# A change to a kernel

A Trainium2 kernel in Tile for eight cores. Each change is traced through the code before it is run; then its result is given, and at the end why.

## The inputs

From the reference program:

~~~python
D_MODEL = 2048
BATCH = 1
SEQ = 256
DEPTH = 1
GRID_W = 64
CTX_LEN = 256
N_HEADS_ATTN = 16
HEAD_DIM = 64
D_ATTN = N_HEADS_ATTN * HEAD_DIM
D_MIX = D_MODEL
D_CONV = D_MIX - D_ATTN
N_CONV_GROUPS = 16
CONV_WIDTH = 3
WIN_H = 8
WIN_W = 16
ROW_BLOCK = 2
D_FF = 5632
ROPE_BASE = 10000.0
EPS = 1e-6
N_MOD = 9
SPLITS = (D_ATTN, 2 * D_ATTN, 3 * D_ATTN, 3 * D_ATTN + D_CONV, 3 * D_ATTN + 2 * D_CONV)
D_IN = 3 * D_ATTN + 3 * D_CONV
kernel_name = "hybrid_na_shortconv_macaron_dit_layer"
_drawn_inputs = setup_float32
def setup_float32(seed: int = 0) -> dict:
    key = jax.random.key(0)
    ks = jax.random.split(key, 24)
    f32 = jnp.float32
    L, D = DEPTH, D_MODEL
    def nrm(k, shape, s):
        return jax.random.normal(k, shape, f32) * s
    def gain(k, shape):
        return 1.0 + 0.05 * jax.random.normal(k, shape, f32)
    return {
        "x": nrm(ks[0], (BATCH, SEQ, D), 1.0),
        "c": nrm(ks[1], (BATCH, D), 1.0),
        "ctx": nrm(ks[2], (BATCH, CTX_LEN, D), 1.0),
        "c_ctx": nrm(ks[3], (D,), 1.0),
        "w_ada": nrm(ks[4], (L, D, N_MOD * D), 0.5 * D ** -0.5),
        "b_ada": nrm(ks[5], (L, N_MOD * D), 0.02),
        "ff1_norm": gain(ks[6], (L, D)),
        "ff1_w_in": nrm(ks[7], (L, D, 2 * D_FF), D ** -0.5),
        "ff1_w_out": nrm(ks[8], (L, D_FF, D), D_FF ** -0.5),
        "mix_norm": gain(ks[9], (L, D)),
        "w_in": nrm(ks[10], (L, D, D_IN), D ** -0.5),
        "q_norm": gain(ks[11], (L, HEAD_DIM)),
        "k_norm": gain(ks[12], (L, HEAD_DIM)),
        "rpb": nrm(ks[13], (L, N_HEADS_ATTN, 2 * WIN_H - 1, 2 * WIN_W - 1), 0.1),
        "conv_w": nrm(ks[14], (L, CONV_WIDTH, D_CONV), CONV_WIDTH ** -0.5),
        "conv_b": nrm(ks[15], (L, D_CONV), 0.02),
        "out_norm_attn": gain(ks[16], (L, D_ATTN)),
        "out_norm_conv": gain(ks[17], (L, D_CONV)),
        "w_out": nrm(ks[18], (L, D_MIX, D), D_MIX ** -0.5),
        "ff2_norm": gain(ks[19], (L, D)),
        "ff2_w_in": nrm(ks[20], (L, D, 2 * D_FF), D ** -0.5),
        "ff2_w_out": nrm(ks[21], (L, D_FF, D), D_FF ** -0.5),
    }
def setup_float32(seed=0):
    import zlib
    import numpy as np
    out = dict(_drawn_inputs(seed))
    spreads = {}
    factors = {'ff1_norm': 7.116,
     'mix_norm': 2.911,
     'q_norm': 8.0,
     'k_norm': 8.0,
     'rpb': 40.716,
     'conv_b': 64.0,
     'out_norm_attn': 25.79,
     'out_norm_conv': 25.75,
     'ff2_norm': 8.0}
    for name, (base, spread) in spreads.items():
        noise = np.random.default_rng([zlib.crc32(name.encode()), seed]).standard_normal(out[name].shape)
        drawn = base * np.exp(spread * noise) if base else spread * noise
        out[name] = __import__('jax').numpy.asarray(drawn.astype(out[name].dtype))
    for name, factor in factors.items():
        out[name] = (out[name] * factor).astype(out[name].dtype)
    return out
def setup_inputs():
    return {k: jnp.asarray(v).astype(jnp.bfloat16) for k, v in setup_float32(0).items()}
~~~

## The kernel

This version passes the check below. Parts that the changes do not touch are left out, as marked.

~~~python
import numpy as np
import ml_dtypes
import concourse.bass as bass
import concourse.tile as tile
from concourse import mybir
BF = mybir.dt.bfloat16
F32 = mybir.dt.float32
F16 = mybir.dt.float16
HS = 2.0 ** -6
ALU = mybir.AluOpType
ACT = mybir.ActivationFunctionType
AX = mybir.AxisListType
# ... lines 13 to 49 left out
def kernel(tc, ins, outs):
# ... lines 51 to 57 left out
    with (
        tc.sbuf_pool(name="cst", bufs=1) as cp,
        tc.sbuf_pool(name="wts", bufs=1) as wp,
# ... lines 61 to 63 left out
    ):
# ... lines 65 to 68 left out
        def PS(shape, dt=F32, bank=None):
            b = rot[nbank[0] % len(rot)] if bank is None else bank
            nbank[0] += bank is None
            return pp.tile(shape, dt, name=f"bank{b}", tag=f"bank{b}")
        hist = []
        DEPTH = [4]
        def bulk(out, in_, depth=None, after=None):
            depth = depth or DEPTH[0]
            i = nc.sync.dma_start(out=out, in_=in_)
            if len(hist) >= depth:
                tc.add_manual_dep(i.ins, hist[-depth].ins.name, SYNC, reason="throttle")
            if after is not None:
                tc.add_manual_dep(i.ins, after.ins.name, SYNC, reason="throttle")
            hist.append(i)
            return i
# ... lines 84 to 86 left out
        pid = nc.sync.partition_id()
# ... lines 88 to 100 left out
        wada = ins["w_ada"][0].rearrange("(p k) c -> p k c", k=16)
        ada_sb = {}
        ADA_SLOT = {1: "wq0", 0: "wq1", 4: "wm0", 3: "wm1", 2: "wm2", 5: "ada", 7: ("ffin9", "ffin11", "ffin13", "ffin15"), 6: ("ffin8", "ffin10", "ffin12", "ffin14"), 8: "ada"}
        def load_ada(j, after=None):
            if isinstance(ADA_SLOT[j], tuple):
                ada_sb[j] = [wp.tile([128, 4, 256], BF, name=f"ada{j}_{q}", tag=t) for q, t in enumerate(ADA_SLOT[j])]
                for q, t in enumerate(ada_sb[j]):
                    bulk(t[:], wada[:, q * 4:(q + 1) * 4, bass.ds(pid * 256 + j * 2048, 256)])
                return
            t = wp.tile([128, 16, 256], BF, name=f"ada{j}", tag=ADA_SLOT[j])
            for hf in range(2):
                bulk(t[:, hf * 8:(hf + 1) * 8, :], wada[:, hf * 8:(hf + 1) * 8, bass.ds(pid * 256 + j * 2048, 256)], after=after)
                after = None
            ada_sb[j] = t
        load_ada(1)
        for cc in range(2):
            nc.sync.dma_start(out=par[12 + 9 * cc:21 + 9 * cc, :], in_=bav[:, bass.ds(pid * 2 + cc, 1), :].rearrange("j c q -> j (c q)"))
        load_ada(0)
        def load_brow(j, tag):
            brow[j] = T([1, 256], BF, f"brow{j}", tag=tag)
            return nc.sync.dma_start(out=brow[j][:], in_=ins["b_ada"][:, bass.ds(pid * 256 + j * 2048, 256)])
# ... lines 122 to 129 left out
        def load_ffin(v, nm, ks, ts, after=None):
            for k in ks:
                t = wp.tile([128, 2, 704], BF, name=f"{nm}{k}", tag=f"ffin{k}")
                bulk(t[:], v[:, k, :, bass.ds(pid * 704, 704)], after=after)
                after = None
# ... lines 135 to 137 left out
        w1o = [wp.tile([128, 2, 2048], BF, name=f"w1o{i}", tag=f"wq{i}") for i in (2,)]
# ... lines 139 to 146 left out
        for nm, v in (("d", HS * HS * EPS), ("h", 64 * EPS), ("o", EPS)):
# ... lines 148 to 181 left out
        def norm_b(xT, i, t):
            t16 = t[:].bitcast(F16)
            for g in range(2):
                ps = PS([128, 8, 128], F16)
# ... lines 186 to 188 left out
                (nc.vector.tensor_copy if g else nc.scalar.copy)((xT[g][:, :, i * 128:(i + 1) * 128] if isinstance(xT, list) else xT[:, g * 8:(g + 1) * 8, i * 128:(i + 1) * 128]), ps[:])
# ... lines 190 to 199 left out
        pps = PS([128, 32], BF)
        nc.tensor.transpose(pps[:, :30], par[:30, :], ident[:30, :30])
        pt = T([128, 32], F32, "pt", pool=cp)
        nc.vector.tensor_copy(pt[:, :30], pps[:, :30])
        pb1 = T([128, 18], F32, "pb1", pool=cp)
        nc.vector.tensor_scalar(pb1[:], pt[:, 12:30], 1.0, None, ALU.add)
        def ada_mm(j, bank=None, hs=(0, 1), ps=None):
            ps = PS([128, 2, 2], F32, bank) if ps is None else ps
            for h in hs:
                for k in range(16):
                    nc.tensor.matmul(ps[:, h, :], lhsT=ada_sb[j][:, k, h * 128:(h + 1) * 128], rhs=csv[:, k, :], start=(k == 0), stop=(k == 15))
            return ps
        class AdaVec:
            def __init__(self, j, tags, nv=1):
                self.j, self.k, self.n = j, 0, nv
                self.acc = [T([128, 256], F32, f"acc{a}{j}", tag=tags[a]) for a in range(2)]
                self.out = [T([128, 256], F16, f"accx{a}") for a in range(2)]
            def step(self, n):
                for i in range(self.k, self.k + n):
                    k, v, a = (i, 0, i % 2) if self.n == 1 else (i // 2, i % 2, i % 2)
                    w = ada_sb[self.j]
                    w = w[k // 4][:, k % 4, :] if isinstance(w, list) else w[:, k, :]
                    c = csf[:, k, v:v + 1]
                    dst = self.out[a] if i >= 16 * self.n - 2 else self.acc[a]
                    if i < 2:
                        nc.vector.tensor_scalar(dst[:], w, c, None, ALU.mult)
# ... lines 226 to 233 stand in the diff
                    for v, outs in enumerate(sets):
                        for a, o in enumerate(outs):
                            nc.tensor.matmul(ps[:, h, v:v + c], lhsT=o[:, h * 128:(h + 1) * 128], rhs=ones[:, 0:c], start=(a == 0), stop=(a == len(outs) - 1))
                return ps
            def row(self, *a, **kw):
                return sum_row(self.j, [o[:] for o in self.out], *a, **kw)
        def sum_row(j, outs, name, dt, mul, tag=None, bank=None):
            ps = PS([128, 256], F32, bank)
            for a, o in enumerate(outs):
                nc.tensor.matmul(ps[:], lhsT=ones[:], rhs=o, start=(a == 0), stop=False)
            nc.tensor.matmul(ps[:], lhsT=ones[0:1, :], rhs=brow[j][:], start=False, stop=True)
            o = T([128, 256], dt, name, tag=tag)
            nc.scalar.activation(o[:], ps[:], ACT.Copy, scale=mul)
            return o
        class AdaProd(AdaVec):
            def __init__(self, j, tags, nv=1, pool=ap, outs=("tb1", "rbc")):
                self.j, self.k, self.n, self.sums = j, 0, nv, []
                self.m = 32 // len(tags) // 2
                self.pr = [T([128, self.m, 256], F16, f"pr{j}{a}", tag=t, pool=pool) for a, t in enumerate(tags)]
                self.out = [T([128, 256], F16, f"accy{a}", tag=outs[a]) for a in range(nv)]
            def step(self, n):
                for i in range(self.k, self.k + n):
                    (v, k), m = divmod(i, 16), self.m
                    w = ada_sb[self.j]
                    w = w[k // 4][:, k % 4, :] if isinstance(w, list) else w[:, k, :]
                    nc.scalar.activation(self.pr[k // m][:, k % m, :], w, ACT.Copy, scale=csf[:, k, v:v + 1])
                    if k % m == m - 1:
                        self.sums += [(v, k // m, h) for h in (4, 2, 1) if 2 * h <= m] + ([(v, k // m, 0)] if k >= m else [])
                self.k += n
            def add(self, n=1):
                for _ in range(min(n, len(self.sums))):
                    v, q, h = self.sums.pop(0)
                    p, o = self.pr[q], self.out[v]
                    if h == 0:
                        nc.vector.tensor_tensor(o[:], o[:], p[:, 0, :], ALU.add)
                    elif h == 1:
                        nc.vector.tensor_tensor(p[:, 0, :] if q else o[:], p[:, 0, :], p[:, 1, :], ALU.add)
                    else:
                        nc.vector.tensor_tensor(p[:, 0:h, :], p[:, 0:h, :], p[:, h:2 * h, :], ALU.add)
        def bias2(j, b=None):
            src = (pt[:, 12:30] if b is None else b[:]).rearrange("p (c j) -> p j c", c=2)[:, j]
            return src.unsqueeze(2).to_broadcast([128, 2, 2])
# ... lines 276 to 282 stand in the diff
            else:
                nc.vector.tensor_tensor(dst, t[:], g, ALU.mult)
        def ada_shift(j, dst, bank=None):
            ps = ada_mm(j, bank)
            return nc.vector.tensor_tensor(dst, ps[:], bias2(j), ALU.add)
        def ada_gate(j, dst, mul):
            ps = ada_mm(j)
            nc.vector.tensor_tensor(dst, ps[:], bias2(j), ALU.add)
            if mul != 1.0:
                nc.vector.tensor_scalar(dst, dst, mul, None, ALU.mult)
        def ag(out, in_, pat, stream=None, extra=()):
            pairs = [(out, in_, pat)] + list(extra)
            with tc.collective(replica_groups=GROUPS, shared_outs=[o for o, _, _ in pairs], sems=1, stream=stream) as cc:
                (recv,) = cc.sems
                n = 0
                for o, i, p in pairs:
                    n += cc.remote_dma_broadcast_einops(o, i, remote_sem=recv, repeat=p, sizes={"a": 4, "p": 16} if "(a p)" in p else None)
                cc.wait_inc(recv, n, acquire=[o for o, _, _ in pairs])
        def ag2(out, in_, out2, in2, mid=None):
            with tc.collective(replica_groups=GROUPS, shared_outs=[out, out2], sems=2) as cc:
                r0, r1 = cc.sems
                n0 = cc.remote_dma_broadcast_einops(out, in_, remote_sem=r0, repeat="R p f -> S p R f")
                if mid:
# ... lines 306 to 314 left out
        def keep_warm(n):
            ps = PS([128, 512], F32)
# ... lines 317 to 322 left out
        ada_scale(1, 0, m1s[:, :, 0:2])
# ... lines 324 to 343 left out
        def swiglu(dst, s, lo, hi):
            nc.vector.scalar_tensor_tensor(dst[0:64], lo, HS, s[0:64], ALU.mult, ALU.mult)
            if hi is not None:
                nc.vector.scalar_tensor_tensor(dst[64:128], hi, HS, s[64:128], ALU.mult, ALU.mult)
        nbank[0] = 0
        banks = [PS([128, 512], F32) for _ in range(6)]
# ... lines 350 to 352 left out
        load_ffin(w1v, "w1_", range(3, 8), w1, after=m1_here)
        ct = [T([128, 2048], BF, f"ct{i}", tag=f"rcv{i}") for i in range(2)]
        bulk(ct[0][:], ins["ctx"][0, 0:128, :])
        load_ffin(w1v, "w1_", range(8, 9), w1)
        bulk(ct[1][:], ins["ctx"][0, 128:256, :])
# ... lines 358 to 369 left out
        for qt in range(2):
            for h in range(2):
                for a in range(2):
                    off = h * 465 + (7 - (2 * qt + 1 - a)) * 31 + 15 - 63
                    src = bass.AP(rp[:].tensor, off, [[1, 64], [31, 4], [1, 64]])
# ... lines 375 to 377 left out
        nc.sync.dma_start(out=xs[:], in_=ins["x"][0].rearrange("(t p) c -> p t c", p=128)[:, :, bass.ds(pid * 256, 256)])
        nc.sync.dma_start(out=csd[:], in_=ins["ctx"][0].rearrange("(t p) c -> p t c", p=128)[:, :, bass.ds(pid * 256, 256)])
        load_ada(2)
        load_ada(3)
        load_ada(4)
        w1o = [wp.tile([128, 2, 2048], BF, name=f"w1o{i}", tag=f"wq{i}") for i in range(2)] + w1o
        for k in range(6):
            n = 128 if k < 5 else 64
            bulk(w1o[k // 2][:n, k % 2, :], ins["ff1_w_out"][0, k * 128:k * 128 + n, :])
        wo = wp.tile([128, 16, 256], BF, name="wo", tag="wo")
        wov = ins["w_out"][0].rearrange("(k p) c -> p k c", p=128)
        wmix = [wp.tile([128, 16, 2, 128], BF, name=f"wmix{i}", tag=f"wm{i}") for i in range(3)]
        wmv = ins["w_in"][0].rearrange("(k p) (s c) -> p k s c", p=128, s=6)
        load_ada(5)
        for hf in range(2):
            bulk(wo[:, hf * 8:(hf + 1) * 8, :], wov[:, hf * 8:(hf + 1) * 8, bass.ds(pid * 256, 256)])
        def load_mix(i, pieces=range(8), after=None):
            for p in pieces:
                k, s = p % 4 * 4, p // 4
                bulk(wmix[i][:, k:k + 4, s, :], wmv[:, k:k + 4, 2 * i + s, bass.ds(pid * 128, 128)], after=after)
                after = None
        load_mix(0)
        for k in range(16):
            if k in (10, 13):
# ... lines 402 to 406 left out
                if i == 1:
# ... lines 408 to 410 left out
                    a2.step(5)
# ... lines 412 to 424 left out
        a3 = AdaProd(3, ("tok0", "tok1"), 2)
        a2.step(5)
        a3.step(6)
        class FFIn:
            def __init__(self, w, h, n, nm):
                self.w, self.h, self.n, self.nm = w, h, n, nm
                ps = PS([128, n], F32)
# ... lines 432 to 435 left out
            def pair(self, i, dst, dst5):
                n = self.n
                ps = PS([128, 2, n], F32)
# ... lines 439 to 450 left out
        for i in range(5):
            ffc.pair(i, hidc[:, i, :], hidc[:, 5, :])
            if i == 1:
                ada_scale(4, 2, g2[:], HS)
            a3.step((10, 9, 7, 0, 0)[i])
            for _ in range((8, 8, 6, 0, 0)[i]):
                a2.step(1)
# ... lines 458 to 461 left out
        def mods_done():
            nc.vector.tensor_scalar(gate1[:], a2.cols()[:], 0.5 / HS, None, ALU.mult)
            nc.vector.scalar_tensor_tensor(gate1[:], bias2(2), 0.5 / HS, gate1[:], ALU.mult, ALU.add)
            nc.vector.tensor_tensor(s2[:], a3.cols()[:], bias2(3), ALU.add)
            shx.shift(s2[:, :, 0])
            shc.shift(s2[:, :, 1])
        t5, p5 = ada_sb[5], ada_sb[5][:].bitcast(F16)
# ... lines 469 to 473 left out
        load_ada(7)
        load_ada(6)
# ... lines 476 to 479 left out
        class FF2In:
            def __init__(self, w, h, n, nm):
                self.w, self.h, self.n, self.nm = w, h, n, nm
                self.ps0 = PS([128, n + 1], F32)
# ... lines 484 to 495 left out
            def pair(self, i, ks, ps=None):
                n = self.n
                ps = PS([128, 2, n + 1], F32) if ps is None else ps
# ... lines 499 to 515 left out
        def shard_T(src, nm):
            o = T([128, 2, 256], F32, nm)
            ps = PS([128, 2, 256], BF)
# ... lines 519 to 531 left out
        nc.vector.tensor_scalar(cgb[:, 0:1], pt[:, 7:8], 1.0 / HS, None, ALU.mult)
# ... lines 533 to 540 left out
        def ff1_out_part(hid, half, snd, Ss):
            for S in Ss:
                d = S * 2 + half
                ps = PS([128, 256], F32)
# ... lines 545 to 556 left out
        def stats_col(dst, srcs, n, bank=None, copy=None):
            m = n // 128
            ps = PS([128, m], F32, bank)
# ... lines 560 to 563 left out
        def rstd_cols(r8, m, nm):
            r = T([128, m], F32, f"rc{nm}")
            nc.vector.tensor_reduce(r[:], r8.rearrange("p r m -> p m r"), AX.X, ALU.add)
            rsqrt(r[:], r[:], HS * HS / D, HS * HS * EPS, [128, m], f"c{nm}")
# ... lines 568 to 573 left out
        def bcast_diags(dst, dg, bank=None):
            ps = PS([128, len(dg), 128], F32, bank)
# ... lines 576 to 581 left out
        class Share:
            def __init__(self, n, nm):
# ... lines 584 to 586 left out
                if nm == "c":
                    self.hf = [T([128, 8, n + 2], F16, f"full{nm}{h}", tag=("cnTa", "cnTb")[h]) for h in range(2)]
                    self.h = lambda k: self.hf[k % 2][:, k // 2, :]
# ... lines 590 to 602 left out
            def stats(self, copy=None, bank=None):
                return stats_col(self.col[:], [self.sq[:, 0, :], self.sq[:, 1, :]], self.n, bank, copy=copy)
            def ap(self, h=None):
                if h is None:
                    return self.full[:].rearrange("p r h f -> p r (h f)"), self.xb[:].rearrange("p h f -> p (h f)")
                return self.hf[h][:], self.xb[:, h, :]
# ... lines 609 to 611 left out
            nc.vector.tensor_tensor(bias[:, qt], bias[:, qt], mask.unsqueeze(1).to_broadcast([128, 2, 256]), ALU.add)
        GA = "R p f -> S p R f"
        A2 = "R p S f -> S p R f"
        x1 = xTs
        x1c = cTs
        shx = Share(256, "x")
        shc = Share(256, "c")
        rx = [T([128, 8, 256], F16, f"rcvx{h}", tag=f"rcv{h}") for h in range(2)]
        rc = [T([128, 8, 256], F16, f"rcvc{h}", tag=f"tok{h}") for h in range(2)]
        cx = tc.collective(replica_groups=GROUPS, sems=9,
                           shared_outs=[t[:] for t in rx + rc] + [shx.full[:], shx.r8[:], shc.hf[0][:], shc.hf[1][:], shc.r8[:]])
        cc = cx.__enter__()
        sm = cc.sems
        LO, HI = range(4), range(4, 8)
        last = [None]
        def send(hid, half, rcv, sem, mid={}):
            snd = T([128, 8, 256], F16, f"snd{half}")
            for S in range(8):
                last[0] = ff1_out_part(hid, half, snd, range(S, S + 1))
                if S in mid:
                    mid[S]()
            return cc.remote_dma_broadcast_einops(rcv[half][:], snd[:], remote_sem=sem, rearrange=A2)
        grow = []
# ... lines 635 to 641 stand in the diff
            a6.add(d)
        n = send(hidx, 0, rx, sm[0], {0: mods_done, 3: lambda: a67(1, 0), 4: lambda: a67(1, 0), 5: lambda: a67(1, 1), 6: lambda: a67(1, 1), 7: lambda: a67(1, 1)})
        cc.wait_inc(sm[0], n, acquire=[rx[0][:]])
        n = send(hidx, 1, rx, sm[1], {S: lambda: a67(1, 1) for S in range(8)})
        resid(x1[:, 0, :], rx[0], xTs[:, 0, :], gate1[:, 0, 0:1])
        shx.half(0, x1[:, 0, :], g2[:, 0, 0:1])
        cc.wait_inc(sm[1], n, acquire=[rx[1][:]])
        def x_res():
            resid(x1[:, 1, :], rx[1], xTs[:, 1, :], gate1[:, 1, 0:1])
            shx.half(1, x1[:, 1, :], g2[:, 1, 0:1])
            o, i = shx.ap()
            return cc.remote_dma_broadcast_einops(o, i, remote_sem=sm[2], repeat=GA)
        nx = []
        g3 = T([128, 2, 2], F32, "g3")
        s3 = T([128, 2, 2], F32, "s3")
        nc0 = send(hidc, 0, rc, sm[4], {0: lambda: a67(1, 1), 1: lambda: a67(1, 1), 2: lambda: (a67(1, 1), grow.append(row5())),
                                        3: lambda: nx.append(x_res()), 4: lambda: a67(0, 1), 5: lambda: a67(0, 1), 6: lambda: a67(0, 0, 3), 7: lambda: a67(0, 0, 3)})
        load_mix(1, range(3, 6), after=last[0])
        hmx = shx.h
        snd = T([128, 8, 256], F16, "snd1")
        ff1_out_part(hidc, 1, snd, range(1))
        shx.stats()
        nx.append(cc.remote_dma_broadcast_einops(shx.r8[:], shx.col[:], remote_sem=sm[3], repeat=GA))
        cc.wait_inc(sm[2], nx[0], acquire=[shx.full[:]])
        cc.wait_inc(sm[3], nx[1], acquire=[shx.r8[:]])
        for S in range(1, 8):
            snd_last = ff1_out_part(hidc, 1, snd, range(S, S + 1))
            if S < 4:
                a6.add(2)
        nc1 = cc.remote_dma_broadcast_einops(rc[1][:], snd[:], remote_sem=sm[5], rearrange=A2)
        cc.wait_inc(sm[4], nc0, acquire=[rc[0][:]])
        def core_sum(r8, m, nm):
            r = T([128, m], F32, f"cs{nm}")
            last[0] = nc.vector.tensor_reduce(r[:], r8.rearrange("p r m -> p m r"), AX.X, ALU.add)
            return r
        rcx = core_sum(shx.r8[:], 2, "x")
        load_mix(1, range(6, 8), after=last[0])
        ars(rcx[:], rcx[:], HS * HS / D, "d")
# ... lines 680 to 683 left out
        def proj(s, h, ks=range(16), ps=None, bank=None):
            ks, ks0 = list(ks), 0
            ps = PS([128, 257], F32, bank) if ps is None else ps
# ... lines 687 to 689 left out
        def scaled(ps, rb, nm, tag):
            b = T([128, 1], F32, f"b{nm}")
            if nm == "c1":
                nc.vector.tensor_scalar(b[:], ps[:, 256:257], HS, None, ALU.mult)
# ... lines 694 to 705 left out
        def head_ss(sq, bank):
            ps = PS([128, 256], F32, bank)
# ... lines 708 to 713 left out
        def head_rot_mm(g, bank):
            ps = PS([128, 256], F32, bank)
# ... lines 716 to 725 left out
        def v_T(ps, rb, nm, tag, t0):
# ... lines 727 to 732 left out
            def fin(bank):
                pv = PS([128, 2, 128], BF, bank)
                for tt in range(2):
                    nc.tensor.transpose(pv[:, tt, :], vb[:, tt * 128:(tt + 1) * 128], ident)
                return lambda: nc.scalar.copy(vv[:, t0:t0 + 2, :], pv[:])
            return fin
        BB = [rot[(nbank[0] + i) % 8] for i in range(8)]
        conv1 = proj(4, hmx, bank=BB[0])
        dgx = [T([128, 128], F32, f"dg{j}") for j in range(2)]
        def dgj(j):
            return lambda: nc.vector.tensor_scalar(dgx[j][:], eyf[:], rcx[:, j:j + 1], None, ALU.mult)
        resid(x1c[:, 0, :], rc[0], cTs[:, 0, :], gate1[:, 0, 1:2], [dgj(0), dgj(1)])
        i = shc.half(0, x1c[:, 0, :], g2[:, 0, 1:2])
        load_ffin(w2v, "w2_", (0,), w2, after=i)
        o, i = shc.ap(0)
        nh0 = cc.remote_dma_broadcast_einops(o, i, remote_sem=sm[6], repeat=GA)
        cc.wait_inc(sm[5], nc1, acquire=[rc[1][:]])
        conv2 = proj(5, hmx, range(8), bank=BB[1])
        bcast_diags(rbx[:].rearrange("p (a b) -> p a b", a=2), dgx, BB[2])
        proj(5, hmx, range(8, 16), conv2)
        resid(x1c[:, 1, :], rc[1], cTs[:, 1, :], gate1[:, 1, 1:2])
        i = shc.half(1, x1c[:, 1, :], g2[:, 1, 1:2])
        load_ffin(w2v, "w2_", range(2, 16, 2), w2, after=i)
# ... lines 756 to 763 stand in the diff
        cc.wait_inc(sm[6], nh0, acquire=[shc.hf[0][:]])
        cc.wait_inc(sm[7], nh1, acquire=[shc.hf[1][:]])
        cc.wait_inc(sm[8], n2, acquire=[shc.r8[:]])
# ... lines 767 to 772 stand in the diff
        cvf = [T([128, 8, 128], BF, f"cvf{t}", tag=("snd0", "cTs")[t]) for t in range(2)]
        cvs = [T([128, 128], BF, f"cvs{t}") for t in range(2)]
        c8 = T([128, 8, 2], F32, "c8")
        ccol = T([128, 2], F32, "ccol")
        csq = T([128, 256], BF, "csq")
        af = [T([128, 8, 128], BF, f"af{qt}", tag=f"rcv{qt}") for qt in range(2)]
        a8 = [T([128, 8, 1], F32, f"a8{qt}") for qt in range(2)]
        acol = [T([128, 1], F32, f"acol{qt}") for qt in range(2)]
        ff0 = [T([128, 8, 130], F16, f"fullf0{h}", tag=("tok0", "snd1")[h]) for h in range(2)]
        xb0 = [T([128, 130], F16, f"xbf0{h}") for h in range(2)]
        ff1 = T([128, 8, 2, 130], F16, "fullf1", tag="tok1")
        xb1 = T([128, 2, 130], F16, "xbf1")
        f8 = [T([128, 16, 1], F32, "r8f0"), T([128, 8, 1], F32, "r8f1")]
        fcol = [T([128, 2], F32, "colf0"), T([128, 1], F32, "colf1")]
        cx = tc.collective(replica_groups=GROUPS, sems=9, shared_outs=[c8[:], ff1[:]] + [t[:] for t in cvf + af + a8 + ff0 + f8])
        cc = cx.__enter__()
        sm = cc.sems
        def gather(pairs, sem):
            return sum(cc.remote_dma_broadcast_einops(o, i, remote_sem=sem, repeat=GA) for o, i in pairs)
        def gate_wo(q):
            nc.gpsimd.tensor_tensor(wo[:, q * 4:q * 4 + 4, :], wo[:, q * 4:q * 4 + 4, :], grow[0][:].unsqueeze(1).to_broadcast([128, 4, 256]), ALU.mult)
        for q in range(4):
            gate_wo(q)
        c1t, c1b = scaled(conv1, rbx[:], "c1", "sil1")
        c2t, c2b = scaled(conv2, rbx[:], "c2", "tc0")
        nc.scalar.activation(c1t[:], c1t[:], ACT.Identity, bias=c1b[:], scale=HS)
        gq, sqq = head_a(qp, rbx[:], 0, "q", "ta0", F16)
        kp = proj(1, hmx, range(8), bank=BB[4])
        prq = head_rot_mm(gq, BB[5])
        ssq = head_ss(sqq, BB[6])
# ... lines 803 to 808 left out
        ars(rcc[:], rcc[:], HS * HS / D, "d")
# ... lines 810 to 813 left out
        kcp = proj(1, hmc, range(0, 16, 2), bank=BB[7])
        x1t = [[T([128, 128], F32, "x1t0", tag="csd"), T([128, 128], F32, "x1t1", tag="xbc")], [T([128, 256], F32, "x1t2", tag="xbx")]]
        pxt = PS([128, 2, 256], F32, BB[5])
# ... lines 817 to 819 left out
        prk = head_rot_mm(gk, BB[0])
        ssk = head_ss(sqk, BB[1])
# ... lines 822 to 825 left out
        rbc = T([128, 256], F32, "rbc")
        bcast_diags(rbc[:].rearrange("p (a b) -> p a b", a=2), dgc, BB[2])
        proj(1, hmc, range(1, 16, 2), kcp)
        rk = head_sqrt(ssk, "k", "tc1")
        t1k = rot_a(gk, "tb1")
        t2k = rot_b(prk, "s51")
        nc.vector.tensor_tensor(t1k[:], t1k[:], t2k[:], ALU.add)
        nc.vector.tensor_tensor(kT[:, 0:256], t1k[:], rk[:], ALU.mult)
        gc, sqc_ = head_a(kcp, rbc[:], 1, "kc", "sil0", F32)
        UNITS = [(qt, h) for qt in range(2) for h in range(2)]
        SB = [BB[5], BB[6], BB[0], BB[3]]
        scb = {u: PS([128, 512], F32, SB[i]) for i, u in enumerate(UNITS)}
        def qk(u, lo):
            qt, h = u
            hp = slice(h * 64, (h + 1) * 64)
            ks = slice(lo * 256, (lo + 1) * 256)
            nc.tensor.matmul(scb[u][:, ks], lhsT=qT[hp, qt * 128:(qt + 1) * 128], rhs=kT[hp, ks], start=False, stop=True, skip_group_check=True)
        mx = T([128, 2, 4], F32, "mx")
        nm = T([128, 4], F32, "nm")
        def lmax(i):
            nc.vector.tensor_reduce(mx[:, 0, i:i + 1], scb[UNITS[i]][:, 0:256], AX.X, ALU.max, negate=True)
        for i, u in enumerate(UNITS):
            nc.tensor.matmul(scb[u][:, 0:256], lhsT=anti, rhs=bias[:, u[0], u[1], :], start=True, stop=False, skip_group_check=True)
# ... lines 849 to 854 stand in the diff
        nc.scalar.activation(warm[:], rkc[:, 0:1], ACT.Exp, scale=0.0)
        for i in range(3):
            lmax(i)
        nc.vector.tensor_tensor(kT[:, 256:512], gc[:], rkc[:], ALU.mult)
        lmax(3)
        for u in UNITS:
            qk(u, 1)
        proj(2, hmx, range(10, 16), vp)
        ypc = PS([128, 256], F32, BB[2])
        for i in range(3):
            nc.tensor.matmul(ypc[:], lhsT=tap[i], rhs=zp[:, i:i + 256], start=(i == 0), stop=(i == 2))
        vcp = proj(2, hmc, bank=BB[4])
        yc = T([128, 256], F32, "yc")
        ycg = T([128, 256], F32, "ycg", tag="tb0")
        prt = [T([128, 2, 512], F16, f"pr{qt}", tag=("hidx", "hidc")[qt]) for qt in range(2)]
        sums = T([128, 4], F32, "sums")
        dgs = {}
        def soft_a(u):
            qt, h = u
            i = qt * 2 + h
            nc.vector.tensor_reduce(mx[:, 1, i:i + 1], scb[u][:, 256:512], AX.X, ALU.max, negate=True)
            nc.vector.tensor_tensor(nm[:, i:i + 1], mx[:, 0, i:i + 1], mx[:, 1, i:i + 1], ALU.min)
            nc.scalar.activation(prt[qt][:, h, :], scb[u][:], ACT.Exp, bias=nm[:, i:i + 1], accum_out=sums[:, i:i + 1])
# ... lines 878 to 883 left out
        def soft_c(u):
            qt, h = u
            ps = PS([128, 4, 128], F32, SB[qt * 2 + h])
            for kt in range(4):
                nc.tensor.matmul(ps[:, kt, :], lhsT=prt[qt][:, h, kt * 128:(kt + 1) * 128], rhs=dgs[u][:], start=True, stop=True)
            pT = T([128, 4, 128], F16, f"pT{qt}{h}", tag={(0, 0): "tb1", (1, 0): "rbc"}.get(u))
            return pT, ps
        def soft_d(u, pT):
            (nc.vector.tensor_copy if u[1] else nc.scalar.copy)(pT[0][:], pT[1][:])
            return pT[0]
        def pv(qt, pts):
            po = PS([128, 128], F32, SB[qt * 2])
            for kt in range(4):
                for h in range(2):
                    hp = slice(h * 64, (h + 1) * 64)
                    nc.tensor.matmul(po[hp], lhsT=vv[:, kt, hp], rhs=pts[h][:, kt, :], start=(kt == 0), stop=(kt == 3), skip_group_check=True)
            asn = T([128, 128], BF, f"asn{qt}")
            asq = T([128, 128], BF, f"asq{qt}")
            nc.vector.tensor_scalar(asn[:], po[:], pt[:, 6:7], None, ALU.mult)
            nc.scalar.activation(asq[:], po[:], ACT.Square)
            return asn, asq
        for u in UNITS:
            soft_a(u)
        vx_fin = v_T(vp, rbx[:], "vx", "ta1", 0)
# ... lines 908 to 913 stand in the diff
        vc_out = vc_fin(BB[4])
        conv0 = proj(3, hmx, range(4), bank=BB[7])
        p00 = soft_d((0, 0), p00)
        vx_out()
        p01 = soft_d((0, 1), p01)
        p10 = soft_d((1, 0), p10)
        vc_out()
        p11 = soft_d((1, 1), p11)
        pvs, na = [], []
        for qt, pts in enumerate(((p00, p01), (p10, p11))):
            asn, asq = pv(qt, pts)
            pvs.append((asn, asq))
            if qt == 0:
                nc.vector.tensor_scalar(yc[:], ypc[:], 1.0 / HS, pt[:, 11:12], ALU.mult, ALU.add)
            na.append(gather([(af[qt][:], asn[:])], sm[qt]))
            proj(3, hmx, (range(4, 6), range(6, 13))[qt], conv0)
        for t, (asn, asq) in enumerate(pvs):
            stats_col(acol[t][:], [asq[:]], 128, (BB[4], BB[1])[t])
            na.append(gather([(a8[t][:], acol[t][:])], sm[8]))
        proj(3, hmx, range(13, 16), conv0)
        nc.scalar.activation(ycg[:], ypc[:], ACT.Identity, bias=cgb[:, 1:2], scale=cgb[:, 0:1])
        nc.scalar.activation(warm[:], sums[:, 0:1], ACT.Abs_reciprocal_sqrt, bias=eps["o"][:], scale=1.0)
        c0b = T([128, 1], F32, "bc0")
# ... lines 937 to 942 left out
        nc.vector.scalar_tensor_tensor(yc[:], c0t[:], c0b[:], yc[:], ALU.add, ALU.mult)
        nc.scalar.activation(csq[:], yc[:], ACT.Square)
        ncv = [gather([(cvf[t][:], cvs[t][:])], sm[2 + t]) for t in range(2)]
        for h in range(2):
            nc.vector.tensor_copy(xb0[h][:, 128:130], s3[:, h, 0:1].to_broadcast([128, 2]))
        nc.vector.tensor_copy(xb1[:, :, 128:130], s3[:, :, 0].unsqueeze(2).to_broadcast([128, 2, 2]))
        for t in range(2):
            cc.wait_inc(sm[t], na[t], acquire=[af[t][:]])
        cc.wait_inc(sm[8], na[2] + na[3], acquire=[a8[t][:] for t in range(2)])
        def w_out_mm(s, src, ps, cols=slice(0, 256)):
            for r in range(8):
                nc.tensor.matmul(ps[:], lhsT=src[:, r, :], rhs=wo[:, s * 8 + r, cols], start=(r == 0), stop=(r == 7))
            return ps
        def rcol(r8, m, nm):
            r = core_sum(r8[:], m, nm)
            ars(r[:], r[:], 1.0 / 1024, "o")
            return r
        x2t = x1t
        ras = [rcol(a8[t], 1, f"a{t}") for t in range(2)]
        pas = [w_out_mm(0, af[0], PS([128, 256], F32, SB[0]))]
        stats_col(ccol[:], [csq[:]], 256, BB[7])
        nc8 = gather([(c8[:], ccol[:])], sm[4])
        for h in range(2):
            nc.vector.scalar_tensor_tensor(x2t[0][h][:], pas[0][:, H[h]], ras[0][:, 0:1], x1t[0][h][:], ALU.mult, ALU.add)
        cc.wait_inc(sm[2], ncv[0], acquire=[cvf[0][:]])
# ... lines 968 to 973 stand in the diff
        junk = [T([128, 256], BF, f"jf{t}", tag="csq") for t in range(1)]
        for h in range(2):
            nc.vector.scalar_tensor_tensor(x2t[0][h][:], pcs[h][:], rcs[:, 0:1], x2t[0][h][:], ALU.mult, ALU.add)
        for h in range(2):
            px = PS([128, 128], F32, (BB[4], SB[0])[h])
            nc.tensor.transpose(px[:], x2t[0][h][:], eyf[:])
            nc.vector.tensor_scalar(xb0[h][:, 0:128], px[:], g3[:, h, 0:1], None, ALU.mult)
            nf.append(gather([(ff0[h][:], xb0[h][:])], sm[5 + h]))
        pc1 = w_out_mm(1, cvf[1], PS([128, 256], F32, BB[7]))
        for h in range(2):
            nc.scalar.activation(junk[0][:, 0:128], x2t[0][h][:], ACT.Square, accum_out=fcol[0][:, h:h + 1])
        nf[1] += gather([(f8[0][:].rearrange("p (r h) o -> p r (h o)", h=2), fcol[0][:])], sm[6])
        nc.vector.scalar_tensor_tensor(x2t[1][0][:], pas[1][:], ras[1][:, 0:1], x1t[1][0][:], ALU.mult, ALU.add)
        nc.vector.scalar_tensor_tensor(x2t[1][0][:], pc1[:], rcs[:, 1:2], x2t[1][0][:], ALU.mult, ALU.add)
        px = PS([128, 2, 128], F32, SB[1])
        for h in range(2):
            nc.tensor.transpose(px[:, h, :], x2t[1][0][:, H[h]], eyf[:])
        for h in range(2):
            xb_done = nc.vector.tensor_scalar(xb1[:, h, 0:128], px[:, h, :], g3[:, h, 0:1], None, ALU.mult)
        nf.append(gather([(ff1[:].rearrange("p r h f -> p r (h f)"), xb1[:].rearrange("p h f -> p (h f)"))], sm[7]))
        nc.scalar.activation(junk[0][:], x2t[1][0][:], ACT.Square, accum_out=fcol[1][:])
        nf[2] += gather([(f8[1][:], fcol[1][:])], sm[7])
        rot[:] = [BB[i] for i in (1, 2, 3, 7, 4, 0, 5, 6)]
        nbank[0] = 0
        cc.wait_inc(sm[5], nf[0], acquire=[ff0[0][:]])
        cc.wait_inc(sm[6], nf[1], acquire=[ff0[1][:], f8[0][:]])
        cc.wait_inc(sm[7], nf[2], acquire=[ff1[:], f8[1][:]])
# ... lines 1001 to 1011 stand in the diff
        hid2, lo2 = [], []
        rb2 = [T([128, 128], F32, f"rb2{t}") for t in range(2)]
        for t in range(2):
            hs = T([128, 5, 128], BF, f"hs{t}", tag=("hidx", "hidc")[t])
            ls = T([64, 128], BF, f"ls{t}")
            hfa = [T([128, 8, 2, 128], BF, f"hfa{t}", tag=("xnT", "cnTa")[t]), T([128, 8, 1, 128], BF, f"hfc{t}", tag=("xTs", "cnTb")[t])]
            hf_ = [hfa, T([128, 8, 2, 128], BF, f"hfb{t}", tag=f"snd{t}")]
            lf = T([128, 4, 128], BF, f"lf{t}", tag=("sq", "tc1")[t])
            ff2 = FF2In(w2, (lambda k: ff0[k % 2][:, k // 2, :]) if t == 0 else (lambda k: ff1[:, k // 2, k % 2, :]), 128, f"f{t}")
            if t == 0:
                ff2.first(EV)
                part = [ff2.pair(i, EV) for i in range(5)]
# ... lines 1024 to 1029 stand in the diff
                for tt in range(2):
                    bcast_diags(rb2[tt][:].unsqueeze(1), dgf[tt])
                ff2.first(OD[1])
            else:
                ff2.first(range(16))
            for i in range(5):
                ps = ff2.pair(i, OD[1], part[i]) if t == 0 else ff2.pair(i, range(16))
# ... lines 1037 to 1043 stand in the diff
                    ag(hfa[0][:].rearrange("p r a f -> p r (a f)"), hs[:, 0:2, :].rearrange("p a f -> p (a f)"), "R p f -> S p R f",
                       extra=[(hfa[1][:].rearrange("p r a f -> p r (a f)"), hs[:, 2:3, :].rearrange("p a f -> p (a f)"), "R p f -> S p R f")])
            ag(hf_[1][:].rearrange("p r a f -> p r (a f)"), hs[:, 3:5, :].rearrange("p a f -> p (a f)"), "R p f -> S p R f",
               extra=[(lf[:], ls[:], "R (a p) f -> S (R p) a f")])
            hid2.append(hf_)
            lo2.append(lf)
        for t in range(2):
            ps = PS([128, 256], F32)
            seq = [(hid2[t][0][a // 2][:, r, a % 2, :], w2o[a // 2][:, a % 2, r, :]) for a in range(3) for r in range(8)]
            seq += [(hid2[t][1][:, r, a, :], w2o[(3 + a) // 2][:, (3 + a) % 2, r, :]) for a in range(2) for r in range(8)]
            seq += [(lo2[t][:, a, :], w2l[:, a, :]) for a in range(4)]
            for i, (l, r) in enumerate(seq):
                nc.tensor.matmul(ps[:], lhsT=l, rhs=r, start=(i == 0), stop=(i == len(seq) - 1))
            if t == 0:
                gtok = a8v.row("gtok", F32, 0.5, "yc")
            ot = T([128, 256], F32, f"ot{t}", tag=("ta0", "tb0")[t])
            nc.vector.tensor_tensor(ot[:], ps[:], gtok[:], ALU.mult)
            ob = T([128, 256], BF, f"ob{t}")
            if t == 0:
                for h in range(2):
                    nc.vector.tensor_tensor(ob[:, H[h]], ot[:, H[h]], x2t[0][h][:], ALU.add)
            else:
                nc.vector.tensor_tensor(ob[:], ot[:], x2t[1][0][:], ALU.add)
            of = T([128, 8, 256], BF, f"of{t}", tag=f"rcv{t}")
            ag(of[:], ob[:], "R p f -> S p R f")
            nc.sync.dma_start(out=outs[0][0, t * 128:(t + 1) * 128, :], in_=of[:].rearrange("p r f -> p (r f)"))
~~~

## The check

Each version is built for the chip and then run in the instruction-level simulator with its race detector on. The run must end, and the outputs must be finite and agree with the reference within bounds. A version can fail by a data race, a semaphore race, a deadlock, NaN or inf, wrong values, a read of memory that it has not written, or a refusal by the build. The simulator fills memory that was never written with NaN and refuses most reads of bytes that still belong to an earlier tile. Tile gives a tile its slot at its first write; tiles of one tag take their slots in the order in which the code first writes them, while other ready work may be reordered; a deadlock over slots is found when the kernel is built. The race detector takes semaphore waits and drains, with what follows from them, as order. Queue order serves between TensorE's matmuls and transposes, except in the row-tile case below; on another engine it does not order a compute instruction's write after an earlier compute instruction's read, whatever the distance. It also counts as data races, when nothing orders them, two engines on one PSUM bank and 32-partition quadrant, reads included; two matmuls from different row tiles of one tiling mode into one bank and quadrant; and two Pool instructions in which different Q7 cores both read or both write the same 16 partitions, the cores being counted from each operand's start partition. A wait on an engine's compute instruction covers its earlier compute instructions. Most reads of SBUF or PSUM bytes last written under another tensor's name are refused, padding included.

## Change 1, to the kernel above

~~~diff
--- before.py
+++ after.py
@@ -226,8 +226,8 @@
                     else:
                         nc.vector.scalar_tensor_tensor(dst[:], w, c, self.acc[a][:], ALU.mult, ALU.add)
                 self.k += n
-            def cols(self, bank=None):
-                ps = PS([128, 2, 2], F32, bank)
+            def cols(self, bank=None, ps=None):
+                ps = PS([128, 2, 2], F32, bank) if ps is None else ps
                 sets = [self.out] if self.n == 1 else [[o] for o in self.out]
                 c = 3 - len(sets)
                 for h in range(2):
@@ -276,7 +276,7 @@
         def ada_scale(j, grow, dst, mul=1.0, bank=None, ps=None):
             ps = ada_mm(j, bank) if ps is None else ps
             t = T([128, 2, 2], F32, f"adat{j}")
-            nc.vector.tensor_tensor(t[:], ps[:], bias2(j, pb1), ALU.add)
+            nc.vector.tensor_tensor(t[:], ps if isinstance(ps, bass.AP) else ps[:], bias2(j, pb1), ALU.add)
             g = pt[:, grow:grow + 2].unsqueeze(2).to_broadcast([128, 2, 2])
             if mul != 1.0:
                 nc.vector.scalar_tensor_tensor(dst, t[:], float(mul), g, ALU.mult, ALU.mult)
@@ -635,7 +635,7 @@
         def row5():
             return sum_row(5, [p5[:, a, :] for a in range(2)], "grow", F16, 1.0)
         a7 = AdaVec(7, ("ta0", "tb0"))
-        a6 = AdaProd(6, ("ffin1", "ffin3", "ffin5", "ffin7"), pool=wp)
+        a6 = AdaProd(6, ("ffin1", "ffin3", "ffin5", "ffin7"), pool=wp, outs=("yc",))
         def a67(n7, n6, d=0):
             a7.step(n7)
             a6.step(n6)
@@ -756,8 +756,6 @@
         o, i = shc.ap(1)
         nh1 = cc.remote_dma_broadcast_einops(o, i, remote_sem=sm[7], repeat=GA)
         qp = proj(0, hmx, range(12), bank=BB[3])
-        ada_scale(7, 4, g3[:], HS, None, a7.cols(BB[4]))
-        nc.vector.tensor_tensor(s3[:], a6.cols(BB[4])[:], bias2(6), ALU.add)
         here = shc.stats(nc.scalar.copy, BB[2])
         proj(0, hmx, range(12, 16), qp)
         n2 = cc.remote_dma_broadcast_einops(shc.r8[:], shc.col[:], remote_sem=sm[8], repeat=GA)
@@ -767,6 +765,10 @@
         cx.__exit__(None, None, None)
         load_ffin(w2v, "w2_", range(1, 13, 2), w2)
         DEPTH[0] = 2
+        ada8 = ada_sb[8] = wp.tile([128, 16, 256], BF, name="ada8", tag=ADA_SLOT[8])
+        def load_ada8(hf, after=None):
+            bulk(ada8[:, hf * 8:(hf + 1) * 8, :], wada[:, hf * 8:(hf + 1) * 8, bass.ds(pid * 256 + 8 * 2048, 256)], after=after)
+        load_ada8(0)
         w2l = wp.tile([128, 4, 256], BF, name="w2l", tag="w2l")
         w2ov = ins["ff2_w_out"][0].rearrange("(r f) c -> f r c", r=8)
         hmc = shc.h
@@ -849,6 +851,9 @@
         for i, u in enumerate(UNITS):
             qk(u, 0)
         vp = proj(2, hmx, range(4), bank=BB[1])
+        ps76 = PS([128, 2, 2, 2], F32, BB[7])
+        a7.cols(ps=ps76[:, 0])
+        a6.cols(ps=ps76[:, 1])
         sskc = head_ss(sqc_, BB[4])
         proj(2, hmx, range(4, 10), vp)
         rkc = head_sqrt(sskc, "kc", "ta0")
@@ -908,6 +913,8 @@
         for u in UNITS:
             soft_b(u)
         vc_fin = v_T(vcp, rbc[:], "vc", "tc0", 2)
+        ada_scale(7, 4, g3[:], HS, None, ps76[:, 0])
+        nc.vector.tensor_tensor(s3[:], ps76[:, 1], bias2(6), ALU.add)
         p00, p01 = soft_c((0, 0)), soft_c((0, 1))
         vx_out = vx_fin(BB[1])
         p10, p11 = soft_c((1, 0)), soft_c((1, 1))
@@ -968,6 +975,7 @@
         cc.wait_inc(sm[4], nc8, acquire=[c8[:]])
         cc.wait_inc(sm[3], ncv[1], acquire=[cvf[1][:]])
         rcs = rcol(c8, 2, "cv")
+        load_ada8(1, last[0])
         pcs = [w_out_mm(1, cvf[0], PS([128, 128], F32, (SB[2], SB[3])[h]), H[h]) for h in range(2)]
         pas.append(w_out_mm(0, af[1], PS([128, 256], F32, SB[1])))
         nf = []
@@ -1001,11 +1009,11 @@
         cx.__exit__(None, None, None)
         nc.scalar.activation(warm[:], g3[:, 0, 0:1], ACT.Silu)
         load_ffin(w2v, "w2_", (13, 15), w2, after=xb_done)
-        load_ada(8)
         for r in range(8):
             nc.sync.dma_start(out=w2l[r * 16:(r + 1) * 16], in_=ins["ff2_w_out"][0, r * 704 + 640:(r + 1) * 704, :].rearrange("(a p) c -> p a c", p=16)[:, :, bass.ds(pid * 256, 256)])
         a8v = AdaProd(8, ("rcv0", "rcv1"))
         load_brow(8, "rbx")
+        a8v.step(12)
         w2o = [wp.tile([128, 2, 8, 256], BF, name=f"w2o{i}", tag=f"wq{i}") for i in range(3)]
         for k in range(5):
             bulk(w2o[k // 2][:, k % 2], w2ov[k * 128:(k + 1) * 128, :, bass.ds(pid * 256, 256)])
@@ -1024,6 +1032,7 @@
                 dgf = []
                 for tt in range(2):
                     dgf.append(diags(rstd_cols(f8[tt][:], 1, f"f{tt}"), 1, tt))
+                a8v.add(3)
                 ff2.first(OD[0])
                 for i in range(5):
                     ff2.pair(i, OD[0], part[i])
@@ -1037,7 +1046,7 @@
                 if i == 0:
                     ff2.begin(rb2[t][:])
                 ff2.finish(i, ps, hs[:, i, :], ls)
-                a8v.step(((0, 2, 2, 2, 2), (3, 3, 2, 0, 0))[t][i])
+                a8v.step(((0, 2, 0, 2, 0), (0, 0, 0, 0, 0))[t][i])
                 if t == 1:
                     a8v.add(2)
                 if i == 2:
~~~

### Trace

1. The diff, hunk by hunk.
 - `cols` gains `ps=`. With it, no bank is taken.
 - `ada_scale` accepts an AP as `ps`.
 - `a6` gets `outs=("yc",)`, so its output `accy0` (F16, 512 bytes a partition) moves from tag `tb1` to `yc`.
 - The two `cols(BB[4])` calls and the writes of `g3` and `s3` leave the first `cx` collective.
 - `ada8` is created earlier on tag `ada`, and its first half (k 0..7) is loaded after `cx.__exit__`.
 - `ps76`, [128,2,2,2] F32 on BB[7], receives both `cols` before `head_ss(sqc_, BB[4])`.
 - `g3` and `s3` are computed after `v_T(vcp, ...)`.
 - `load_ada8(1, last[0])` follows `rcs`.
 - `load_ada(8)` goes. `a8v.step(12)` and `a8v.add(3)` are added, and the later step counts shrink.

2. Shapes in `cols`. `ps76[:, 0]` is [128,2,2], and `ps[:, h, v:v + c]` slices it exactly as a tile would be sliced. For `a7`, `n == 1`, so `sets = [self.out]` and `c = 3 - 1 = 2`. The only v is 0 and columns 0:2 are written for h = 0 and h = 1. `a6` has nv = 1 and one output, so c is again 2. All eight F32 columns of `ps76` are written before any read. In `ada_scale` an AP goes through unchanged, and a tile still takes `[:]`. If a slice were some other class, `ps[:]` would select the same elements. Closed.

3. Do the accumulation groups in BB[7] spoil each other? Each `a7` h issues start=True with `accx0`, then start=False with `accx1`. The Trainium skill (PSUM) states that `first_mm` clears the bits of the whole 2 KiB bank in the written quadrants, but not the data. The order is a7 h0 (two matmuls, complete), a7 h1 (two, complete), a6 h0, a6 h1 (one each, start and stop). No group is open when another start clears the bits, and completed data stays. The open group `vp` (BB[1]) and the scores (BB[5], BB[6], BB[0], BB[3]) lie in other banks. Closed by the order of the `for h in range(2)` loops.

4. Is BB[7] free, and is its slot order free of a cycle? The printed tenants are `kcp`, `ps76`, `conv0`. `kcp` gets its last matmuls in `proj(1, hmc, range(1, 16, 2), kcp)` and is consumed by `gc, sqc_ = head_a(kcp, rbc[:], 1, "kc", "sil0", F32)`, before `ps76`. `ps76` ends with the two VectorE reads, `ada_scale(7, ...)` and the `s3` add. Both precede `conv0 = proj(3, hmx, range(4), bank=BB[7])`. Those reads need only the `cols` matmuls, `bias2` and `pt`; neither waits on `conv0`. PE stalls at `conv0` at most until they finish. The PE/VectorE pairs on the bank are dependencies through tiles and slot release, so they are ordered. No collision and no slot deadlock.

5. Are `a7` and `a6` complete before `cols`? `a7` steps: the first send gives 5 (S = 3..7), the second 8, the third 3 (S = 0..2), total 16. Its last two steps, i = 14 and 15, write `self.out`. `a6`: 3 + 8 + 3 + 2 = 16. With four tags, m = 32//4//2 = 4. The sums are 2 for the first group and 3 for each of three others, 11 in all. The adds are 3 + 3 from the third send and 2 each at S = 1, 2, 3, capacity 12. All are in code before `cols`. Closed.

6. Do the outputs survive until the later `cols`? The only printed users of `accx0`/`accx1` are `a2` and `a7`; `a8v` is an `AdaProd` and uses `accy`. The `a7` scratch tags `ta0`, `tb0` are not read by `cols`. For `a6`, had the output stayed on `tb1`, `t1k = rot_a(gk, "tb1")` would be written earlier in code than `cols` and would wait on a release behind it. The tag `yc` avoids that. The next printed `yc` tenant is `yc`, first written in the `pv` loop at qt = 0, well after `a6.cols`. Its F32 tile is 1024 bytes, so the 512-byte tile adds no space. `gtok` comes later still. Lines left out might use these tags; no printed line does.

7. Are `g3` and `s3` read between their old and new places? The printed reads are the `xb0[h][:, 128:130]` and `xb1` copies of `s3`, the `xb0`/`xb1` scalings by `g3`, and the `warm` Silu. All follow the new writes. VectorE takes one PSUM operand in each add, which is legal. Closed.

8. Does `ada8` overwrite `ada5` too early? The tag `ada` holds `ada5`, whose alias `p5` is read by `row5()` in the third send at S = 2. The `ada8` DMA's slot waits for that release, and nothing in `row5` waits on a DMA queued behind `ada8`. Half 0 fills k 0..7 and half 1 fills k 8..15, 8·256 elements each, with the same source slice that `load_ada` forms at j = 8. Every byte is written before `a8v` reads it.

9. Can the sync queue lock? With DEPTH 2, half 0 waits on `hist[-2]`, which is `w2_9`; half 1 waits on `w2_11` and `last[0]`. `last[0]` at that point is the `tensor_reduce` in `rcol(c8, 2, "cv")`. That reduce needs `sm[4]` and `c8`, whose gather is earlier in code than half 1. The odd loads before it need `ffin1`..`ffin7` (the `a6` products, finished in step 5) and `ffin9`, `ffin11` (pieces of `ada7`, finished by `a7`). `cols` reads only the outputs, so moving it holds none of these slots. No cycle.

10. `a8v` counts. m = 32//2//2 = 8. `step(12)` covers k = 0..11; k = 7 queues h = 4, 2, 1. `add(3)` at t = 0 pops exactly these: p[0:4] += p[4:8], p[0:2] += p[2:4], then `o` = p0 + p1. The loop at t = 0 gives 0+2+0+2+0 = 4, so k reaches 16, and k = 15 queues h = 4, 2, 1, 0. At t = 1 the steps are 0 and `add(2)` pops 2, then 2, so all seven sums finish before `a8v.row`. Sixteen products enter `o` once each.

11. Slots for `a8v`. `rcv0`/`rcv1` held `af[0]`/`af[1]`, last read by `w_out_mm(0, af[0], ...)` and `pas.append(w_out_mm(0, af[1], ...))`, both before `step(12)`. `of0` and `of1` come after the sums and wait for release. The output on `tb1` follows `pT00`, read in `pv`. ScalarE waits in `step(12)` only on the `ada8` DMAs, whose prerequisites are earlier in code. Closed.

12. Weighing. No fault was found. The riskiest new access is `ps76` on BB[7] between `kcp` and `conv0`, closed by the two VectorE reads standing before `conv0 = proj(3, ...)`. Next is the prolonged life of `accx` and of `accy0` on `yc`, closed by the `yc` write in the `pv` loop. The residue is a tag use in the left-out lines. The forecast is a pass.

Verdict before the run: it passes the check (chance of passing: 86 in 100).

### Result

The version passed the check.

## Why change 1 passed

A near version deadlocked:

~~~text
concourse.bass_interp.DeadlockException: Deadlock detected!
Tile rot1_1744 (needed by I-1745, InstTensorTensor from kernel.py::720) is waiting for a slot of tag 'tb1' of pool 'act' (bufs=1); all of that tag's slots are held by accy0_1131.
Tile bank2_1760 (needed by I-1766, InstMatmult from kernel.py::850) is waiting for a slot of tag 'bank2' (without tag= or offset=, a tile's tag is its name) of pool 'ps' (bufs=1); all of that tag's slots are held by bank2_1722.
If the tiles on a line above must be live at the same time, raise bufs= for their tag or give some of them another tag.
[cut]
~~~

From that version to this one:

~~~diff
--- before.py
+++ after.py
@@ -636,5 +636,5 @@
             return sum_row(5, [p5[:, a, :] for a in range(2)], "grow", F16, 1.0)
         a7 = AdaVec(7, ("ta0", "tb0"))
-        a6 = AdaProd(6, ("ffin1", "ffin3", "ffin5", "ffin7"), pool=wp)
+        a6 = AdaProd(6, ("ffin1", "ffin3", "ffin5", "ffin7"), pool=wp, outs=("yc",))
         def a67(n7, n6, d=0):
             a7.step(n7)
~~~

The place most easily broken is `accy0`, the output of `a6`. The change moves `a6.cols` behind the rotation of the x keys, so `accy0` must live past `t1k = rot_a(gk, "tb1")`. With `outs=("yc",)` it holds the `yc` slot instead, and the next printed `yc` write, in the `pv` loop at `qt == 0`, comes after `a6.cols(ps=ps76[:, 1])`.

The near version differs only in that argument. The default `outs=("tb1", "rbc")` put `accy0` on `tb1`. Its message says `rot1_1744` waits for `tb1`, held by `accy0_1131`; the waiter is likely `t1k`. The reader that would release `accy0` is a TensorE matmul in `a6.cols`, later in code than the score matmuls. One of those is likely I-1766, which waits for `bank2`, probably still held by `prk`, whose VectorE reader stands behind the blocked rotation. That closes the cycle.

The kernel before the change kept `tb1` safely because it ran `a6.cols(BB[4])` inside the first `cx` collective, before the rotation. The deciding rule: a slot is given at first write, tiles of one tag in code order, as the stated check says, and it is freed only after its tile's last use; the kernel's `tc.manual_schedule` keeps each engine in code order, so a last use that stands behind a blocked instruction cannot free it.

On a chip. No chip run of this version is shown, and a pass in the simulator leaves that open.

The trace in hindsight. The forecast was right, and step 6 decided it: it predicted the `tb1` wait that the near version hit.

Step 4, "The printed tenants are `kcp`, `ps76`, `conv0`": five are printed under an explicit `BB[7]`, with the `stats_col` of `ccol` and `pc1` later.

Step 11, "ScalarE waits in `step(12)` only on the `ada8` DMAs": its products also wait for the `rcv0`/`rcv1` slots, freed by the `w_out_mm(0, af[...])` matmuls.

Neither error changes the verdict. Step 9's `w2_11` assumes no other `bulk` call in left-out lines. The pass settles step 12's doubt about left-out tag users, as far as the build and simulator go.

To carry over. When a reader is moved later, list every tile it reads and check whether a tile of the same tag is first written before the reader's new place; if one is, check that the reader does not wait for that write or for work behind it. A cycle can run through a PSUM bank held on another engine.
